# A change to a kernel

A Trainium2 kernel in Tile. Each change is traced through the code before it is run; then its result is given, and at the end why.

## The inputs

From the reference program:

~~~python
D_MODEL = 1024
BATCH = 1
SEQ = 512
DEPTH = 1
HEAD_DIM = 64
SSD_HEADS = 16
SSD_GROUPS = 2
SSD_STATE = 128
SSD_CONV = 4
SSD_CHUNK = 128
SSD_WIDTH = SSD_HEADS * HEAD_DIM
SSD_BC_WIDTH = SSD_GROUPS * SSD_STATE
SSD_XBC_WIDTH = SSD_WIDTH + 2 * SSD_BC_WIDTH
FOX_HEADS = 16
FOX_WIDTH = FOX_HEADS * HEAD_DIM
Q_BLOCK = 128
MIX_WIDTH = SSD_WIDTH + FOX_WIDTH
D_FF = 2816
FFN_CONV = 3
NORM_EPS = 1e-6
Z_END = SSD_WIDTH
XBC_END = Z_END + SSD_XBC_WIDTH
DT_END = XBC_END + SSD_HEADS
Q_END = DT_END + FOX_WIDTH
K_END = Q_END + FOX_WIDTH
V_END = K_END + FOX_WIDTH
IN_COLS = V_END + FOX_HEADS
PLE_DIM = 256
EPS = 1e-6
RET_HEADS = 4
RET_DK = 128
RET_DV = 128
RET_CHUNK = 128
SWA_HEADS = 8
SWA_KV_HEADS = 2
SWA_GROUP = SWA_HEADS // SWA_KV_HEADS
SWA_HD = 64
WINDOW = 128
N_GROUPS = 4
EXPERTS_PER_GROUP = 8
N_EXPERTS = N_GROUPS * EXPERTS_PER_GROUP
EXPERT_FF = 256
TOP_K = 2
RET_QK = RET_HEADS * RET_DK
RET_V = RET_HEADS * RET_DV
SWA_Q = SWA_HEADS * SWA_HD
def setup_inputs(seed=0):
    out = dict(first_inputs(seed))
    for name, value in second_inputs(seed + 1).items():
        if name != "x":
            out[name + "_2"] = value
    return out
def setup_inputs(seed=0):
    import zlib
    import numpy as np
    out = dict(_drawn_inputs(seed))
    spreads = {}
    factors = {'fox_q_norm_w': 6.348,
     'fox_k_norm_w': 5.681,
     'ffn_conv_b': 2.714,
     'mix_norm_g_2': 3.065,
     'ret_gn_g_2': 5.331,
     'ret_gn_b_2': 5.211,
     'q_norm_g_2': 8.0,
     'k_norm_g_2': 6.74,
     'attn_sinks_2': 115.165,
     'ffn_norm_g_2': 2.806,
     'b_router_group_2': 18.085,
     'b_router_expert_2': 6.475,
     'ple_gate_norm_g_2': 38.424,
     'ple_norm_g_2': 125.081}
    for name, (base, spread) in spreads.items():
        noise = np.random.default_rng([zlib.crc32(name.encode()), seed]).standard_normal(out[name].shape)
        drawn = base * np.exp(spread * noise) if base else spread * noise
        out[name] = jnp.asarray(drawn.astype(out[name].dtype))
    for name, factor in factors.items():
        out[name] = (out[name] * factor).astype(out[name].dtype)
    return out
~~~

## The kernel

This version passes the check below. Parts that the changes do not touch are left out, as marked.

~~~python
import math
from contextlib import ExitStack, contextmanager, nullcontext
import numpy as np
import concourse.bass as bass
import concourse.tile as tile
from concourse import mybir
F32 = mybir.dt.float32
F32R = mybir.dt.float32r
BF16 = mybir.dt.bfloat16
I32 = mybir.dt.int32
AF = mybir.ActivationFunctionType
OP = mybir.AluOpType
AX = mybir.AxisListType
PSUM = bass.MemoryType.PSUM
DRAM = bass.MemoryType.DRAM
T = 512
NT = 4
D = 1024
KB = 8
# ... lines 20 to 27 left out
N_EXP = 32
SLOTS = 64
# ... lines 30 to 37 left out
COMBINED = 30
# ... lines 39 to 77 left out
def _prepare(inp):
# ... lines 79 to 103 left out
    a["wpleg"] = _tiles_b(g["w_ple_gate_2"][0], 512)
# ... lines 105 to 119 left out
    rows = [
# ... lines 121 to 139 left out
class Chip:
    def __init__(self, tc, ctx, a, dbg=None):
# ... lines 142 to 144 left out
        self.const = ctx.enter_context(tc.tile_pool(name="const", bufs=1))
# ... lines 146 to 148 left out
        self.small = ctx.enter_context(tc.tile_pool(name="small", bufs=2))
        self.psum = ctx.enter_context(tc.tile_pool(name="psum", bufs=1, space=PSUM))
        self.dram = ctx.enter_context(tc.tile_pool(name="dram", bufs=1, space=DRAM))
    def name(self, s):
        self.n += 1
        return f"{s}_{self.n}"
    def acc(self):
        return self.psum.tile([128, 512], F32, name=self.name("acc"), tag="acc", bufs=4)
    def aux(self):
        return self.psum.tile([128, 512], F32, name=self.name("aux"), tag="aux", bufs=4)
    def sm(self, shape, dt=F32, tag=None, bufs=None, pool=None):
        return (pool or self.small).tile(shape, dt, name=self.name(tag), tag=tag, bufs=bufs)
    def split(self, hi, lo, src, engines="sv"):
        nc = self.nc
        if engines[0] == "s":
            nc.scalar.activation(hi, src, AF.Copy)
        else:
            nc.vector.tensor_copy(hi, src)
        (nc.vector if engines[1] == "v" else nc.gpsimd).tensor_tensor(lo, src, hi.bitcast(F32), op=OP.subtract)
# ... lines 168 to 170 left out
    def fetch(self, src, queue=None):
        raw = self.raw()
        (queue or self.nc.sync).dma_start(raw[:, :src.shape[-1]], src)
        return raw
# ... lines 175 to 186 left out
        self.raws, self.pairs = (_in_turn([(r[0], r[i]) for r in rings]) for i in (1, 2))
# ... lines 188 to 201 left out
        ps = self.acc()
        w = self.weights(src)
        for kb in range(k):
# ... lines 205 to 207 left out
    def proj_halves(self, xt, srcs, eat):
        ws = [self.weights(src) for src in srcs]
        ps = [self.acc() for _ in srcs]
        for half in range(2):
# ... lines 212 to 219 left out
    def proj_b(self, xt, src, eat, n=256):
        k = src.shape[-1] // n
        per = 1024 // n
        ws = []
# ... lines 224 to 226 left out
    def proj_bt(self, xt, srcs, eat, n=256, raws=()):
        k = srcs[0].shape[-1] // n
        per = 1024 // n
        raws = list(raws)
        ws = [[self.split_weights(raws.pop(0), "sg") if raws else self.weights(src[:, k0 * n:min(k, k0 + per) * n])
               for k0 in range(0, k, per)] for src in srcs]
        for tp in range(NT // 2):
            ps = [self.acc().rearrange("p (a b) -> p a b", a=2) for _ in srcs]
            for ti in range(2):
                t = 2 * tp + ti
                xb = _block(xt, t)
# ... lines 238 to 243 left out
    def proj_b_loaded(self, xt, wsel, k, eat, n=256):
# ... lines 245 to 253 left out
    def rsqrt(self, ss, scale, tag="rs", pool=None, more=None):
# ... lines 255 to 276 left out
    def row(self, key, pool, tag="row", t=None, queue=None):
# ... lines 278 to 282 left out
    def transpose(self, out, src, rows=128):
        self.nc.tensor.transpose(out, src, self.ident[:rows, :rows])
    def normalize(self, xt_, wrow, out, scratch, n=D):
        nc = self.nc
        ss = self.sm([128, 1], tag="nss")
# ... lines 288 to 307 left out
    def columns(self):
# ... lines 309 to 311 left out
        self.rows = self.const.tile([128, 108], F32, name="rows")
        nc.sync.dma_start(self.rows, a["rows"][:, :108].to_broadcast([128, 108]))
    def col(self, key, i=0, n=1):
        o = COLS_OFF[key][0] + i
        return self.cols[:, o:o + n]
# ... lines 317 to 320 left out
    return [pool.tile([128, k, T], F32R, name=c.name(tag + s), tag=tag + s, bufs=1) for s in "hl"]
def first_mixer(c, xt, zraws):
    tc, nc, a = c.tc, c.nc, c.a
    v, s, pe = nc.vector, nc.scalar, nc.tensor
    xpool = c.tc.alloc_tile_pool(name="x", bufs=1, side="right")
    mixs = [c.sm([128, KB, 128], tag=f"x{t}", pool=xpool) for t in range(NT)]
    fin = tc.alloc_tile_pool(name="foxin", bufs=1, side="right")
    zp = tc.alloc_tile_pool(name="z", bufs=1, side="right")
# ... lines 329 to 336 left out
    ps = c.acc()
    for kb in range(KB):
# ... lines 339 to 342 left out
    ps = c.aux()
    for t in range(NT):
        c.transpose(ps[:, t * 32:t * 32 + 32], dtT[:, t * 128:t * 128 + 128], 32)
    gate = zp.tile([128, NT, 32], F32, name="gate")
# ... lines 347 to 352 left out
    s.activation(u, u, AF.Exp, scale=-1.0)
# ... lines 354 to 371 left out
    ps = c.aux()
# ... lines 373 to 375 left out
    sums = c.dram.tile([2, 16, T], F32, name="sums")
    for i in range(2):
        ps = c.aux()
# ... lines 379 to 388 left out
    with tc.tile_pool(name="ssd", bufs=1) as p:
        nrow = c.row("n_ssd", p)
        for g in range(2):
# ... lines 392 to 446 left out
            for t in range(NT):
# ... lines 448 to 450 left out
                at = acs[:, t, hs]
# ... lines 452 to 492 left out
    with tc.tile_pool(name="fox", bufs=1) as p:
        offs = [0, 128, 384, 768]
        def scores(qs, kd, kl, ncum):
# ... lines 496 to 498 left out
            for t in range(NT):
# ... lines 500 to 505 left out
                ns = p.tile([128, T], F32, name=c.name("ns"), tag="ns", bufs=3)
# ... lines 507 to 543 left out
        for hg in range(4):
            qk = []
            for i in range(2):
                r = fin.tile([128, NT, 4, 64], F32, name=c.name("qk"), tag=f"qk{i}", bufs=2)
                ss = c.sm([128, NT, 4], tag="qss")
                def eat(tp, ps):
                    ps4 = ps.rearrange("p t (h d) -> p t h d", h=4)
                    sq = fin.tile([128, 2, 4, 64], F32, name=c.name("sq"), tag="sq", bufs=1)
                    s.activation(sq, ps4, AF.Square)
                    s.activation(r[:, 2 * tp:2 * tp + 2], ps4, AF.Copy)
                    v.tensor_reduce(ss[:, 2 * tp:2 * tp + 2], sq, axis=AX.X, op=OP.add)
# ... lines 555 to 599 left out
def add_product(c, x, xt, src, done=None):
    for n in range(2):
        c.proj_b(xt, src(n), residual(c, x, n))
    def eat(t, i, ps):
        o = x[t][:, 512 + i * 256:768 + i * 256]
        c.nc.vector.tensor_tensor(o, ps, o, op=OP.add)
        if i and done:
            done(t)
    c.proj_bt(xt, [src(2), src(3)], eat)
def residual(c, x, n):
    def eat(tp, ps):
        for ti in range(2):
            o = x[2 * tp + ti][:, n * 256:n * 256 + 256]
            c.nc.vector.tensor_tensor(o, ps[:, ti], o, op=OP.add)
    return eat
def resplit(c, xt, src, kbs):
    for kb in kbs:
        c.split(xt[0][:, kb, :], xt[1][:, kb, :], src[:, kb, :])
class Norm:
    def __init__(self, c, x, xt, w, work, tag="xn", bufs=3):
        self.c, self.x, self.xt, self.w = c, x, xt, w
        self.scratch = lambda: c.sm([128, D], tag=tag, bufs=bufs, pool=work)
    def block(self, t):
        xn = self.scratch()
        self.c.normalize(self.x[t], self.w, xn, xn)
        self.c.to_xt(xn, _block(self.xt, t))
# ... lines 626 to 632 left out
        for half in range(2):
# ... lines 634 to 663 left out
def second_mixer(c, x, xt, xtp, xpool, extra):
# ... lines 665 to 678 left out
    with tc.tile_pool(name="ret", bufs=1) as p:
# ... lines 680 to 722 left out
        def outputs(t, sc, state):
# ... lines 724 to 744 left out
            yg = p.tile([128, 4, 128], F32, name=c.name("ryg"), tag="ryg", bufs=2)
# ... lines 746 to 753 left out
        pled = ple_values(c, p)
# ... lines 755 to 759 left out
    with tc.tile_pool(name="swa", bufs=1) as p:
# ... lines 761 to 781 left out
        for src, ss, n, tg in ((kk, kss, 8, "kr"), (q, qss, 32, "qr2")):
# ... lines 783 to 786 left out
        nc.gpsimd.tensor_scalar(sqn, c.col("sqn"), 64 ** -0.5, None, op0=OP.mult)
        skn = c.col("skn")
        nsink = c.sm([128, 8], tag="nsink", bufs=1)
        nc.gpsimd.tensor_scalar(nsink, c.srow("sinks"), -1.0, None, op0=OP.mult)
        pk = c.aux()
# ... lines 792 to 795 left out
        for g in range(2):
            src = slice(64 * g, 64 * g + 64)
            for o in (0, 64):
                s.activation(kd[g][o:o + 64], pk[src], AF.Copy, scale=skn[src])
            for o in (0, 64):
                v.scalar_tensor_tensor(kl[g][o:o + 64], pk[src], skn[src], kd[g][src].bitcast(F32),
                                       op0=OP.mult, op1=OP.subtract)
        qs = []
        for pr in range(4):
            pq = c.aux()
            for t in range(NT):
                c.transpose(pq[:, t * 128:t * 128 + 128], q[:, t, 2 * pr:2 * pr + 2].rearrange("p h d -> p (h d)"))
            for i in range(2):
                hi, lo = slice(64 * i, 64 * i + 64), slice(64 - 64 * i, 128 - 64 * i)
                o = p.tile([128, T], F32R, name=f"sqs{2 * pr + i}")
                s.activation(o[hi], pq[hi], AF.Copy, scale=sqn[hi])
                v.scalar_tensor_tensor(o[lo], pq[hi], sqn[hi], o[hi].bitcast(F32), op0=OP.mult, op1=OP.subtract)
                qs.append(o)
        qp.release()
        def values(t, g, pb, nb):
            po = c.aux()
            for b in range(nb):
                pt = c.aux()
                for hh in range(4):
                    c.transpose(pt[:, hh * 128:hh * 128 + 128], pb[:, hh, b * 128:b * 128 + 128])
                pT = [p.tile([128, 512], F32R, name=c.name("spT"), tag="spT" + k, bufs=2) for k in "hl"]
                c.split(pT[0], pT[1], pt)
# ... lines 823 to 827 left out
            s.activation(tmp, p4[64:128], AF.Copy)
# ... lines 829 to 831 left out
        for t in range(NT):
            tb = slice(t * 128, t * 128 + 128)
            nk = 256 if t else 128
            k0 = (t - 1) * 128 if t else 0
            for g in range(2):
# ... lines 837 to 841 left out
                for hh in range(4):
                    h = 4 * g + hh
                    sc = c.aux()
                    pe.matmul(sc[:, :nk], qs[h][:, tb], kd[g][:, k0:k0 + nk], start=True, stop=False)
                    pe.matmul(sc[:, :nk], qs[h][:, tb], kl[g][:, k0:k0 + nk], start=False, stop=True)
                    ns = p.tile([128, 256], F32, name=c.name("sns"), tag="sns", bufs=5)
                    v.tensor_tensor_reduce(ns[:, :nk], sc[:, :nk], sbias[:, h * 256 + 256 - nk:h * 256 + 256],
                                           scale=-1.0, scalar=nsink[:, h:h + 1], op0=OP.add, op1=OP.min,
                                           accum_out=nm[:, hh:hh + 1])
                    s.activation(pb[:, hh, :nk], ns[:, :nk], AF.Exp, scale=-1.0, bias=nm[:, hh:hh + 1],
# ... lines 852 to 858 left out
                pending.append((t, g, pb, nk // 128))
# ... lines 860 to 869 left out
    with tc.tile_pool(name="merge", bufs=1) as p:
        for i in range(KB):
# ... lines 872 to 874 left out
        xr2, xs2 = ([p.tile([128, 4, T], F32R, name=n + k) for k in "hl"] for n in ("xr2", "xs2"))
        resplit(c, xr2, xr, range(4))
        resplit(c, xs2, xs, range(4))
        for i in range(KB // 2):
            w = c.weights(a["w_ret_o_2"][i])
            for j in range(2):
                f = 2 * i + j
                ps = c.acc()
                for kb in range(4):
                    o = slice(j * 512 + kb * 128, j * 512 + kb * 128 + 128)
                    c.mm3(ps, (w[0][:, o], w[1][:, o]), (xr2[0][:, kb, :], xr2[1][:, kb, :]), kb == 0, kb == 3)
                v.tensor_tensor(gsum[:, f], gsum[:, f], ps, op=OP.mult)
        for i in range(KB // 2):
            w = c.weights(a["w_swa_o_2"][i])
            for j in range(2):
# ... lines 890 to 892 left out
                ps = c.acc()
                for kb in range(4):
                    o = slice(j * 512 + kb * 128, j * 512 + kb * 128 + 128)
# ... lines 896 to 898 left out
        xt = _xt_tiles(c, xtp, "xt")
        resplit(c, xt, gsum, range(KB))
# ... lines 901 to 904 left out
    xpool = tc.alloc_tile_pool(name="x2", bufs=1, side="right")
# ... lines 906 to 911 left out
    routing.last(xt, [a["wout2"][n] for n in (2, 3)])
    return xpool, x, routing, pled
class Chunks:
# ... lines 915 to 918 left out
    def tile(self, dt=F32):
        pool, tag, n = self.rings[self.n % len(self.rings)]
        self.n += 1
        return pool.tile([128, 1024], dt, name=self.c.name("wc"), tag=tag, bufs=n)
    def fetch(self, src, queue=None):
        w = self.tile()
        (queue or self.c.nc.sync).dma_start(w, src)
        return w
class Pair:
    def __init__(self, c, p, rows, chunks, wgu, wdn, queue=None):
        self.c, self.p, self.n = c, p, len(wgu)
        fetch = lambda ws, i: [chunks.fetch(w[:, i * 1024:i * 1024 + 1024], queue) for w in ws]
        self.wu = [fetch(wgu, i) for i in range(4)]
        self.wd = [fetch(wdn, i) for i in range(2)]
        self.rows = rows.tile([64 * self.n, D], F32, name=c.name("ye"), tag="ye", bufs=2)
    def half(self, i):
        return slice(64 * i, 64 * i + 64)
    def up(self, xg):
        c, p, r = self.c, self.p, 64 * self.n
        ps = c.acc()
        for kb in range(KB):
            for i in range(self.n):
                c.nc.tensor.matmul(ps[self.half(i)], xg(kb, i), self.wu[kb // 2][i][:, kb % 2 * 512:kb % 2 * 512 + 512],
                                   start=kb == 0, stop=kb == KB - 1)
        self.hid = p.tile([r, 256], F32, name=c.name("hid"), tag="hid", bufs=2)
        c.nc.scalar.activation(self.hid, ps[:r, 0:256], AF.Silu)
        c.nc.vector.tensor_tensor(self.hid, self.hid, ps[:r, 256:512], op=OP.mult)
    def turn(self):
        c, p, r = self.c, self.p, 64 * self.n
        pt = c.aux()
        for j in range(2):
# ... lines 950 to 963 stand in the diff
def overflow(c, x, routing, slot, wt, extra, pled, out):
    tc, nc, a = c.tc, c.nc, c.a
    queue = nc.gpsimd
    v, s, pe = nc.vector, nc.scalar, nc.tensor
    iota = routing.cst[:, :256]
    rounds = nc.values_load(extra[0:1, 0:1], min_val=0, max_val=T // SLOTS - 1,
                            skip_runtime_bounds_check_because="the count of tokens bounds it")
    some = nc.values_load(extra[0:1, 1:2], min_val=0, max_val=1, skip_runtime_bounds_check_because="0 or 1")
    wgu, wdn = a["wgu"].rearrange("e p c -> (e p) c"), a["wdn"].rearrange("e p c -> (e p) c")
    with tc.For_i(0, some, 1):
        ring = c.more_ring(2, 5)
        p = tc.alloc_tile_pool(name="over", bufs=1)
        rel = p.tile([128, 2, NT], F32, name="rel")
        v.tensor_scalar(rel, slot, float(N_EXP * SLOTS), None, op0=OP.subtract)
        hf = [_hf_tile(c, routing.p, t) for t in range(NT)]
        w = c.row("n_ffn2", p, queue=queue)
        for t in range(NT):
            xi = c.sm([128, D], tag="x3", bufs=1, pool=p)
            queue.dma_start(xi, routing.xd[t * 128:t * 128 + 128])
            xn = c.sm([128, D], tag="x3n", bufs=1, pool=p)
            c.normalize(xi, w, xn, xn)
            c.split(hf[t][:, 0], hf[t][:, 1], xn)
        more_rounds(c, p, ring, x, hf, rel, wt, iota, wgu, wdn, rounds)
        xt = BlockTiles(c, routing.p)
        ple = p.tile([128, NT, D], F32, name="ople")
        r = []
        for t in range(NT):
            queue.dma_start(ple[:, t], pled[t])
            xn = c.sm([128, D], tag="x3n", bufs=1, pool=p)
            ss = c.sm([128, 1], tag="nss")
            s.activation(xn, x[t], AF.Square, accum_out=ss)
            r.append(c.rsqrt(ss, 1.0 / D, f"or{t}"))
            c.to_xt(x[t], xt(t))
        for n in range(2):
            w = [gate_weights(c, c.fetch(a["wpleg"][n][:, i * 1024:i * 1024 + 1024], queue), i) for i in range(4)]
            for t in range(NT):
                ps = c.acc()
                gate(c, ps, xt(t), w)
                g = c.sm([128, 512], tag="osg", bufs=2, pool=p)
                ns = slice(n * 512, n * 512 + 512)
                gated(c, g, ps, r[t], x[t][:, ns], ple[:, t, ns], out[t * 128:t * 128 + 128, ns], queue=queue)
        p.release()
        c.less_ring(ring)
def more_rounds(c, p, ring, x, hf, rel, wt, iota, wgu, wdn, rounds):
    tc, nc = c.tc, c.nc
    v, s, pe = nc.vector, nc.scalar, nc.tensor
    chunks = Chunks(c)
    chunks.add(ring, "wr", 2)
    chunks.add(ring, "wh", 5)
    with tc.For_i(0, rounds * N_EXP * SLOTS, N_EXP * SLOTS) as r:
        with tc.For_i(0, N_EXP, 1) as e:
            ohe = p.tile([128, NT, SLOTS], F32R, name="ohe")
            ohw = p.tile([SLOTS, NT, 128], F32, name="ohw")
            for t in range(NT):
                o = p.tile([128, 2, SLOTS], F32, name="ohe0")
                for k in range(2):
                    v.tensor_scalar(o[:, k], iota[:, :SLOTS], rel[:, k, t:t + 1], None, op0=OP.is_equal)
                v.tensor_tensor(ohe[:, t], o[:, 0], o[:, 1], op=OP.add)
                for k in range(2):
                    v.tensor_scalar(o[:, k], o[:, k], wt[:, k, t:t + 1], None, op0=OP.mult)
                v.tensor_tensor(o[:, 0], o[:, 0], o[:, 1], op=OP.add)
                ps = c.aux()
                c.transpose(ps[:SLOTS, :128], o[:, 0])
                s.copy(ohw[:, t], ps[:SLOTS, :128])
            v.tensor_scalar(rel, rel, float(SLOTS), None, op0=OP.subtract)
            xg = p.tile([128, KB, SLOTS], F32, name="xge")
            for kb in range(KB):
                ps = c.aux()
# ... lines 1032 to 1036 left out
            rows = bass.ds(e * 128, 128)
            ex = Pair(c, p, p, chunks, [wgu[rows]], [wdn[rows]], nc.gpsimd)
            ex.up(lambda kb, i: xg[:, kb])
            ex.turn()
            y = ex.down()
            for t in range(NT):
                for n in range(2):
                    ps = c.acc()
                    ns = slice(n * 512, n * 512 + 512)
                    pe.matmul(ps, ohw[:, t], y[:, ns], start=True, stop=True)
                    v.tensor_tensor(x[t][:, ns], x[t][:, ns], ps, op=OP.add)
def _hf_tile(c, p, t):
    return p.tile([128, 2, D], F32R, name=c.name("hf"), tag=f"hf{t}", bufs=1)
class BlockTiles:
    def __init__(self, c, p):
        self.make = lambda t: _hf_tile(c, p, t).rearrange("p x (k n) -> p x k n", k=KB)
        self.tiles = {}
# ... lines 1054 to 1057 left out
class Routing:
    def __init__(self, c, x):
# ... lines 1060 to 1063 left out
        self.ring = tc.alloc_tile_pool(name="ring2", bufs=1, side="right")
        self.rp = rp = tc.alloc_tile_pool(name="route", bufs=1, side="right")
# ... lines 1066 to 1069 left out
        self.wr = rp.tile([128, KB, 40], F32, name="wr")
        nc.sync.dma_start(self.wr, a["wr"].rearrange("p (k e) -> p k e", k=KB))
        v.tensor_tensor(self.wr, self.wr, c.col("n_ffn2", 0, KB)[:, :, None].to_broadcast([128, KB, 40]), op=OP.mult)
# ... lines 1073 to 1077 left out
        self.pl, self.rs, self.xn, self.ee, self.ss = {}, {}, {}, {}, self.sm([2, NT], "rss")
        self.xd = c.dram.tile([T, D], F32, name="x3d")
        self.strib = p.tile([128, 128], BF16, name="strib")
        v.tensor_tensor(self.strib, c.tri, c.ident, op=OP.subtract)
# ... lines 1082 to 1087 left out
        self.slot = c.small.tile([128, 2, NT], F32, name="slot", bufs=1)
    def sm(self, shape, tag, dt=F32):
        return self.rp.tile([128] + shape, dt, name=self.c.name(tag), tag=tag)
    def last(self, xt, srcs):
        c, x = self.c, self.x
        pe, v, s = c.nc.tensor, c.nc.vector, c.nc.scalar
        ws = [[self.split_chunk(c, src[:, k * 1024:k * 1024 + 1024], src is srcs[-1] and k) for k in range(2)] for src in srcs]
        hT, acc = {}, {}
        def turn(t, q):
            if t not in hT:
                hT[t] = self.rp.tile([128, KB, 128], F32, name=c.name("hT"), tag="hT", bufs=2)
            ps = c.aux()
            for j in range(4):
                c.transpose(ps[:, j * 128:j * 128 + 128], x[t][:, (q + j) * 128:(q + j + 1) * 128])
            s.copy(hT[t][:, q:q + 4], ps.rearrange("p (j t) -> p j t", j=4))
        def square(t, h):
            s.activation(self.hf[t][:, h, :512], x[t][:, h * 512:h * 512 + 512], AF.Square, accum_out=self.ss[:, h, t:t + 1])
        def logits(t, kbs=range(KB)):
            if kbs[0] == 0:
                self.pl[t] = c.aux()[:, :40]
            for kb in kbs:
                pe.matmul(self.pl[t], hT[t][:, kb], self.wr[:, kb], start=kb == 0, stop=kb == KB - 1)
        def product(t, i, kbs=range(KB)):
            if t % 2 == 0 and kbs[0] == 0:
                acc[i] = c.acc().rearrange("p (a b) -> p a b", a=2)
            for kb in kbs:
                w, o = ws[i][kb // 4], kb % 4 * 256
                c.mm3(acc[i][:, t % 2], tuple(h[:, kb, t * 128:t * 128 + 128] for h in xt),
                      (w[0][:, o:o + 256], w[1][:, o:o + 256]), kb == 0, kb == KB - 1)
            if kbs[-1] == KB - 1:
                o = x[t][:, 512 + i * 256:768 + i * 256]
                self.added = v.tensor_tensor(o, acc[i][:, t % 2], o, op=OP.add)
        first, rest = range(4), range(4, KB)
        with self.c.tc.manual_schedule(engines={mybir.EngineType.PE, mybir.EngineType.Activation}):
            product(0, 0)
            turn(0, 0)
# ... lines 1124 to 1132 left out
            turn(2, 0)
            square(2, 0)
            product(2, 0)
            turn(1, 4)
            square(1, 1)
            product(2, 1, first)
            logits(1)
            self.choose((0, 1))
            turn(3, 0)
            square(3, 0)
            product(2, 1, rest)
            self.scale(0)
            self.scale(1)
            product(3, 0)
            turn(2, 4)
            square(2, 1)
            product(3, 1, first)
            logits(2)
            self.choose((2,))
            self.scale(2)
            logits(3, first)
# ... lines 1154 to 1156 left out
            turn(3, 4)
            logits(3, rest)
            self.choose((3,))
            self.scale(3)
            self.rank((2,))
            self.rank((3,))
    def split_chunk(self, c, src, beside):
        if not beside:
            return c.weights(src)
        h, l = (self.ring.tile([128, 1024], F32R, name=c.name("wc"), tag="wc", bufs=RING2) for _ in "hl")
        c.split(h, l, c.fetch(src))
        return h, l
    def choose(self, ts):
        c, v = self.c, self.c.nc.vector
        n, tt = len(ts), slice(ts[0], ts[-1] + 1)
        rs = c.rsqrt(self.ss[:, 1, tt], 1.0 / D, f"rr{ts[0]}", self.rp, self.ss[:, 0, tt])
        for i, t in enumerate(ts):
            self.rs[t] = rs[:, i:i + 1]
            v.scalar_tensor_tensor(self.lg[:, t].rearrange("p g e -> p (g e)"), self.pl[t], self.rs[t], self.rb,
# ... lines 1176 to 1178 left out
        def top(k, vals):
            m, o = self.m[k][:, tt], self.o[k][:, tt]
            v.tensor_reduce(m, vals, axis=AX.X, op=OP.max)
# ... lines 1182 to 1184 left out
            v.scalar_tensor_tensor(flat(i), eidx[:, None, :8].to_broadcast([128, 5 * n, 8]), 64.0, flat(o),
                                   op0=OP.subtract, op1=OP.mult)
            im = sm([5], "tm")
            v.tensor_reduce(im, i, axis=AX.X, op=OP.min)
            v.tensor_tensor(o, i, im[:, :, :, None].to_broadcast([128, n, 5, 8]), op=OP.is_equal)
# ... lines 1190 to 1193 left out
        o.append(top(1, rest))
# ... lines 1195 to 1199 left out
        tmp, self.ee[ts[0]] = self.sm([2, n, 32], f"rtmp0{n}"), self.sm([2, n], f"ree{ts[0]}")
        v.tensor_tensor(tmp, oh, eidx[:, None, None, :].to_broadcast([128, 2, n, 32]), op=OP.mult)
        v.tensor_reduce(self.ee[ts[0]], tmp, axis=AX.X, op=OP.add)
    def rank(self, ts):
        c, n, tt = self.c, len(ts), slice(ts[0], ts[-1] + 1)
        v, pe = c.nc.vector, c.nc.tensor
        ps = c.aux()[:, :n * 32].rearrange("p (t e) -> p t e", t=n)
        for i, t in enumerate(ts):
# ... lines 1208 to 1213 left out
        v.tensor_reduce(rk, tmp, axis=AX.X, op=OP.add)
        v.tensor_copy(ri, rk)
        slot = self.slot[:, :, tt]
        v.scalar_tensor_tensor(slot, self.ee[ts[0]], float(SLOTS), rk, op0=OP.mult, op1=OP.add)
        v.tensor_scalar(ri, ri, 6, None, op0=OP.logical_shift_right)
        v.scalar_tensor_tensor(slot, ri, float((N_EXP - 1) * SLOTS), slot, op0=OP.mult, op1=OP.add)
    def scale(self, t):
        if t < SPLIT:
            self.halve(t)
        else:
            self.xn[t] = self.rp.tile([128, D], F32, name=self.c.name("xn"), tag="xn", bufs=NT - SPLIT)
            self.c.nc.scalar.activation(self.xn[t], self.x[t], AF.Copy, scale=self.rs[t])
    def halve(self, t):
        x, h, rs = self.x[t], self.hf[t], self.rs[t]
        self.c.nc.scalar.activation(h[:, 0], x, AF.Copy, scale=rs)
        self.c.nc.vector.scalar_tensor_tensor(h[:, 1], x, rs, h[:, 0].bitcast(F32), op0=OP.mult, op1=OP.subtract)
def experts(c, x, routing, xtp, pled, out):
    tc, nc, a = c.tc, c.nc, c.a
    v, s, pe = nc.vector, nc.scalar, nc.tensor
    p, rp, hf, slot, both = routing.p, routing.rp, routing.hf, routing.slot, routing.both
    iota = routing.cst[:, :256]
# ... lines 1235 to 1238 left out
    def onehot(oq, t, s4):
        o = op.tile([128, 256], F32, name=c.name("oht"), tag="oht", bufs=1)
        v.tensor_scalar(o, iota, s4[:, 0, t:t + 1], None, op0=OP.is_equal)
        return v.scalar_tensor_tensor(oq[:, t], iota, s4[:, 1, t:t + 1], o, op0=OP.is_equal, op1=OP.add)
    def gather(ps, oq, kbs, ts, whole=()):
        for j, kb in enumerate(kbs):
            ks = slice(kb * 128, kb * 128 + 128)
            for t in ts:
# ... lines 1247 to 1259 left out
    for t in range(NT):
        for kb in range(0, KB, 2):
            if t == 0:
                parts.append(part(c.acc()))
            gather(parts[kb // 2], oq, (kb, kb + 1), (t,), whole)
    ring3 = tc.alloc_tile_pool(name="ring3", bufs=1)
    moe, p0 = p, tc.alloc_tile_pool(name="exp0", bufs=1)
    chunks = Chunks(c)
    chunks.add(routing.ring, "wc", RING2)
    chunks.add(ring3, "wc", RING3)
    for k, n in zip("rhl", (RING[0], RING[1], RING[1])):
        chunks.add(c.base, "w" + k, n)
    def slots4(q):
        s4 = c.sm([128, 2, NT], tag="s4")
        v.tensor_scalar(s4, slot, float(256 * q), None, op0=OP.subtract)
        return s4
    def xg_tile(q):
        return (p if q % 2 else p0).tile([128, KB, 4, 64], F32, name=c.name("xg"), tag="xg", bufs=1)
    def onehots(q):
        s4 = slots4(q)
        oq = onehot_tile()
        for t in range(NT):
            onehot(oq, t, s4)
        return oq, q
    def dispatch(oq, xg, kb, ps=None):
        if ps is None:
            ps = part(c.aux())
            gather(ps, oq, (kb, kb + 1), range(NT))
        for j in range(2):
            xk, pk, g = xg[:, kb + j], ps[:, j].rearrange("p (e n) -> p e n", e=4), c.col("n_ffn2", kb + j)
            if kb % 4:
                s.activation(xk, pk, AF.Copy, scale=g)
            else:
                r = v.tensor_scalar(xk, pk, g, None, op0=OP.mult)
        return r if kb % 4 == 0 else None
# ... lines 1295 to 1411 stand in the diff
    later = ExitStack()
    later.enter_context(tc.issue_after(taken.ins))
    for t in whole:
        routing.halve(t)
    sm, (m1, m2) = routing.sm, routing.m
    pr5 = sm([NT, 5, 8], "pr5")
    v.tensor_tensor(pr5, routing.lg, m1[:, :, :, None].to_broadcast([128, NT, 5, 8]), op=OP.subtract)
    s.activation(pr5, pr5, AF.Exp)
    p1, p2 = sm([NT, 5], "p1"), sm([NT, 5], "p2")
    v.tensor_reduce(p1, pr5, axis=AX.X, op=OP.add)
    v.reciprocal(p1, p1)
    v.tensor_tensor(p2, m2, m1, op=OP.subtract)
    s.activation(p2, p2, AF.Exp)
    v.tensor_tensor(p2, p2, p1, op=OP.mult)
    sel, pk = sm([2, NT, 4], "sel"), sm([2, NT], "pk")
    for k, m in enumerate((p1, p2)):
        v.tensor_tensor(sel[:, k], m[:, :, 1:], routing.o[0][:, :, 0, 0:4], op=OP.mult)
    v.tensor_reduce(pk, sel, axis=AX.X, op=OP.add)
# ... lines 1430 to 1433 left out
    wt = c.small.tile([128, 2, NT], F32, name="wt", bufs=1)
    sloti = c.small.tile([128, 2, NT], I32, name="sloti", bufs=1)
    v.tensor_tensor(wt, pk, den[:, None, :].to_broadcast([128, 2, NT]), op=OP.mult)
    pc = c.aux()
    for t in range(NT):
        pe.matmul(pc[:, :32], routing.onesb, both[:, t], start=t == 0, stop=t == NT - 1)
    routing.counts = op.tile([128, N_EXP], F32, name="counts")
    v.tensor_copy(routing.counts, pc[:, :32])
    cmax = sm([1], "rcmax")
    v.tensor_reduce(cmax, pc[:, :32], axis=AX.X, op=OP.max)
# ... lines 1444 to 1450 left out
    c.dbg("wt", wt)
    rows = COMBINED * SLOTS
    ydram = c.ydram
    first = c.small.tile([128, 2, NT], F32, name="first", bufs=1)
    v.tensor_scalar(first, slot, float(rows), None, op0=OP.is_lt)
    v.tensor_tensor(first, first, wt, op=OP.mult)
    v.tensor_copy(sloti, slot)
    num, occ = (op.tile([128, N_EXP // 2], F32, name=k) for k in ("num", "occ"))
    pn = c.aux()[:, :1]
# ... lines 1460 to 1462 left out
    for i in range(2):
        h = slice(64 * i, 64 * i + 64)
        v.tensor_scalar(occ[h], counts[h, i], float(64 * i), num[h, 0:1], op0=OP.add, op1=OP.is_gt)
    v.tensor_scalar(num, iota[:, :N_EXP // 2], 128.0, num[:, 0:1], op0=OP.mult, op1=OP.add)
    v.scalar_tensor_tensor(num, num, -float(FAR), occ, op0=OP.add, op1=OP.mult)
    rowi = op.tile([128, N_EXP // 2], I32, name="rowi")
    v.tensor_scalar(rowi, num, float(FAR), None, op0=OP.add)
    xrow = op.tile([128, NT], F32, name="xrow")
    v.tensor_scalar(xrow, iota[:, :NT], 128.0, pn, op0=OP.mult, op1=OP.add)
    v.tensor_copy(occ[:, 0:1], extra[:, 1:2])
    v.scalar_tensor_tensor(xrow, xrow, -float(FAR), occ[:, 0:1].to_broadcast([128, NT]), op0=OP.add, op1=OP.mult)
    xrowi = op.tile([128, NT], I32, name="xrowi")
    v.tensor_scalar(xrowi, xrow, float(FAR), None, op0=OP.add)
    for t in range(NT):
        scatter(routing.xd, xrowi[:, t:t + 1], x[t], T)
    nxt = onehots(1)
    later.close()
    rp.release()
    p = tc.alloc_tile_pool(name="exp", bufs=1)
    ring4 = tc.alloc_tile_pool(name="ring4", bufs=1)
    chunks.add(ring4, "wc", RING4)
    with tc.manual_schedule(engines={mybir.EngineType.PE}):
        for e in range(0, N_EXP, 2):
            q, e4 = divmod(e, 4)
# ... lines 1487 to 1504 stand in the diff
                yg = [_hf_tile(c, moe, t).bitcast(F32) for t in range(NT)]
                for t in range(NT):
                    for k in range(2):
                        nc.gpsimd.indirect_dma_start(out=yg[t][:, k], out_offset=None, in_=ydram[:, :],
                                                     in_offset=bass.IndirectOffsetOnAxis(ap=sloti[:, k, t:t + 1], axis=0),
                                                     bounds_check=rows - 1, oob_is_err=False)
    with tc.manual_schedule(engines={mybir.EngineType.PE, mybir.EngineType.Activation, mybir.EngineType.DVE, mybir.EngineType.Pool}):
        tail()
    for pool in (ring4, p, p0, ring3, op):
        pool.release()
    routing.ring.release()
    overflow(c, x, routing, slot, wt, extra, pled, out)
    moe.release()
def ple_values(c, p):
    nc, a = c.nc, c.a
    v, s = nc.vector, nc.scalar
    pled = c.dram.tile([NT, 128, D], F32, name="pled")
    w = c.row("n_ple", p)
    hi, lo = (w.rearrange("p (k t) -> p k t", k=2) for w in c.weights(a["pT"]))
    ws = [c.weights(a["wple"][kb]) for kb in range(2)]
    for t in range(NT):
        tb = slice(t * 128, t * 128 + 128)
        o = p.tile([128, D], F32, name=c.name("ple"), tag="ple", bufs=2)
        sq = c.sm([128, 2], tag="pss")
        ss = c.sm([128, 1], tag="pss1")
        for n in range(2):
            ns = slice(n * 512, n * 512 + 512)
            ps = c.acc()
            for kb in range(2):
                c.mm3(ps, (hi[:, kb, tb], lo[:, kb, tb]), (ws[kb][0][:, ns], ws[kb][1][:, ns]), kb == 0, kb == 1)
            s.activation(o[:, ns], ps, AF.Copy)
            s.activation(ps, ps, AF.Square, accum_out=sq[:, n:n + 1])
        v.tensor_reduce(ss, sq, axis=AX.X, op=OP.add)
        r = c.rsqrt(ss, 1.0 / D, "pr")
        nc.gpsimd.tensor_tensor(o, o, w, op=OP.mult)
        s.activation(o, o, AF.Copy, scale=r)
        nc.gpsimd.dma_start(pled[t], o)
    return pled
def gate_weights(c, raw, i, hl=None):
    h, l = hl or c.split_tiles()
    for j in range(2):
        o, g = slice(j * 512, j * 512 + 512), c.col("n_pleg", i % 4 * 2 + j)
# ... lines 1547 to 1555 stand in the diff
def gated(c, g, ps, r, x, ple, out, eng=None, queue=None):
    nc = c.nc
    nc.scalar.activation(g, ps, AF.Sigmoid, scale=r)
    (eng or nc.gpsimd).tensor_tensor(g, g, ple, op=OP.mult)
    nc.vector.tensor_tensor(g, g, x, op=OP.add)
    (queue or nc.sync).dma_start(out, g)
def emit(tc, a, out, dbg=None, stop=None):
    with ExitStack() as ctx:
        c = Chip(tc, ctx, a, dbg)
        nc = c.nc
        xin = []
        x0 = tc.alloc_tile_pool(name="x0", bufs=1, side="right")
        for t in range(NT):
            xin.append(c.sm([128, D], tag="xin", bufs=NT, pool=x0))
            nc.sync.dma_start(xin[t], a["x"][t * 128:t * 128 + 128])
            if t == 0:
                c.setup()
                w = c.row("n_mix", x0)
                raws = [c.fetch(a["wz"][0, :, 0:1024])]
                c.columns()
                raws.append(c.fetch(a["wz"][0, :, 1024:2048]))
        xtp = tc.alloc_tile_pool(name="xt", bufs=1)
        xt = _xt_tiles(c, xtp, "xt")
# ... lines 1579 to 1583 left out
        mixs, mixf, xpool, mixf_pool = first_mixer(c, xt, raws)
        xt = _xt_tiles(c, xtp, "xt")
        for t in range(NT):
            tb = slice(t * 128, t * 128 + 128)
            c.split(xt[0][:, :, tb], xt[1][:, :, tb], mixs[t])
# ... lines 1589 to 1596 left out
        xt = _xt_tiles(c, xf, "xf")
        resplit(c, xt, mixf, range(KB))
        norm = Norm(c, x, _xt_tiles(c, xtp, "xt"), c.row("n_ffn", work), work)
        add_product(c, x, xt, lambda n: a["wout"][n, :, 2048:], norm.block)
# ... lines 1601 to 1605 left out
        xt, extra = ffn(c, x, norm.xt, lambda: Norm(c, x, _xt_tiles(c, xtp, "xt"), c.row("n_mix2", work), work))
# ... lines 1607 to 1609 left out
        xpool, x, routing, pled = second_mixer(c, x, xt, xtp, xpool, extra)
        for t in range(NT):
            c.dbg("x3", x[t], t)
        experts(c, x, routing, xtp, pled, out)
# ... lines 1614 to 1626 left out
~~~

## The check

Each version is built for the chip and then run in the instruction-level simulator with its race detector on. The run must end, and the outputs must be finite and agree with the reference within bounds. A version can fail by a data race, a semaphore race, a deadlock, NaN or inf, wrong values, a read of memory that it has not written, or a refusal by the build. The simulator fills memory that was never written with NaN and refuses most reads of bytes that still belong to an earlier tile. Tile gives a tile its slot at its first write; tiles of one tag take their slots in the order in which the code first writes them, while other ready work may be reordered; a deadlock over slots is found when the kernel is built.

## Change 1, to the kernel above

~~~diff
--- before.py
+++ after.py
@@ -950,14 +950,17 @@
             c.transpose(pt[:, j * r:j * r + r], self.hid[:, j * 128:j * 128 + 128], r)
         self.hT = p.tile([128, 2, r], F32, name=c.name("hT"), tag="hT", bufs=2)
         c.nc.vector.tensor_copy(self.hT, pt[:, :2 * r].rearrange("p (j n) -> p j n", j=2))
+    def products(self, halves=False):
+        c = self.c
+        ps = [c.acc() for _ in range(2)]
+        for j, n in sorted(((j, n) for j in range(2) for n in range(2)), key=lambda jn: jn[::-1] if halves else jn):
+            for i in range(self.n):
+                c.nc.tensor.matmul(ps[n][self.half(i)], self.hT[:, j, self.half(i)],
+                                   self.wd[j][i][:, n * 512:n * 512 + 512], start=j == 0, stop=j == 1)
+        return ps
     def down(self):
         c, r = self.c, 64 * self.n
-        ps = [c.acc() for _ in range(2)]
-        for j in range(2):
-            for n in range(2):
-                for i in range(self.n):
-                    c.nc.tensor.matmul(ps[n][self.half(i)], self.hT[:, j, self.half(i)],
-                                       self.wd[j][i][:, n * 512:n * 512 + 512], start=j == 0, stop=j == 1)
+        ps = self.products()
         c.nc.scalar.activation(self.rows[:, :512], ps[0][:r], AF.Copy)
         c.nc.vector.tensor_copy(self.rows[:, 512:], ps[1][:r])
         return self.rows
@@ -1295,117 +1298,120 @@
     def scatter(out, at, src, n):
         nc.gpsimd.indirect_dma_start(out=out[:, :], out_offset=bass.IndirectOffsetOnAxis(ap=at, axis=0), in_=src,
                                      in_offset=None, bounds_check=n - 1, oob_is_err=False)
-    def turned(oT, w):
+    def weighted():
         s4 = slots4(7)
-        sums = p.tile([128, NT], F32, name="wsum")
+        ow, o2 = (p.tile([128, n, 128], F32, name=name) for name, n in (("ohw", NT), ("ohw2", 1)))
         for t in range(NT):
-            o = [p.tile([128, 128], F32, name=c.name("ohw"), tag=tag, bufs=1) for tag in ("ohw", "ohw2")]
-            for k in range(2):
-                v.tensor_scalar(o[k], iota[:, 128:], s4[:, k, t:t + 1], wt[:, k, t:t + 1], op0=OP.is_equal, op1=OP.mult)
-            v.tensor_tensor(o[0], o[0], o[1], op=OP.add)
-            ps = c.aux()
-            c.transpose(ps[:, :128], o[0])
-            v.tensor_scalar(oT[:, t * 128:t * 128 + 128], ps[:, :128], 0.0, None, op0=OP.is_gt)
-            v.tensor_reduce(sums[:, t:t + 1], ps[:, :128], axis=AX.X, op=OP.add)
-        v.tensor_reduce(w, sums, axis=AX.X, op=OP.add)
+            for k, o in enumerate((ow[:, t], o2[:, 0])):
+                v.tensor_scalar(o, iota[:, 128:], s4[:, k, t:t + 1], wt[:, k, t:t + 1], op0=OP.is_equal, op1=OP.mult)
+            v.tensor_tensor(ow[:, t], ow[:, t], o2[:, 0], op=OP.add)
+        return ow
+    def turned(ow, oT, w):
+        ps = c.aux()
+        for t in range(NT):
+            c.transpose(ps[:, t * 128:t * 128 + 128], ow[:, t])
+        v.tensor_scalar(oT, ps, 0.0, None, op0=OP.is_gt)
+        v.tensor_reduce(w, ps, axis=AX.X, op=OP.add)
+    def fetch_gate(i, queue=None):
+        return chunks.fetch(a["wpleg"][i // 4][:, i % 4 * 1024:i % 4 * 1024 + 1024], queue)
     def tail():
-        y = last.rows
         xt = BlockTiles(c, moe)
         junk = op.tile([128, D], F32, name="junk", tag="ohq", bufs=1)
-        raws, w, pairs, r = [], [], {}, {}
-        def fetch(i):
-            raws.append(chunks.fetch(a["wpleg"][i // 4][:, i % 4 * 1024:i % 4 * 1024 + 1024], nc.sync if i < 4 else nc.scalar))
-        def split(i):
-            w.append(gate_weights(c, raws[i], i, [chunks.tile(F32R) for _ in "hl"]))
-        def half(n):
+        w, pairs, r = {i: [chunks.tile(F32R) for _ in "hl"] for i in range(4)}, {}, {}
+        def high(i):
+            if i not in w:
+                w[i] = [chunks.tile(F32R) for _ in "hl"]
+            for j in range(2):
+                o = slice(j * 512, j * 512 + 512)
+                s.activation(w[i][0][:, o], raws[i][:, o], AF.Copy, scale=c.col("n_pleg", i % 4 * 2 + j))
+        def low(i):
+            for j in range(2):
+                o = slice(j * 512, j * 512 + 512)
+                v.scalar_tensor_tensor(w[i][1][:, o], raws[i][:, o], c.col("n_pleg", i % 4 * 2 + j),
+                                       w[i][0][:, o].bitcast(F32), op0=OP.mult, op1=OP.subtract)
+        def half(n, ps):
             ns = slice(n * 512, n * 512 + 512)
-            s.activation(yh[:, ns], y[:, ns], AF.Copy, scale=ws)
-            v.scalar_tensor_tensor(yl[:, ns], y[:, ns], ws, yh[:, ns].bitcast(F32), op0=OP.mult, op1=OP.subtract)
+            s.activation(yh[:, ns], ps, AF.Copy, scale=ws)
+            v.scalar_tensor_tensor(yl[:, ns], ps, ws, yh[:, ns].bitcast(F32), op0=OP.mult, op1=OP.subtract)
         def pair(t):
             pairs[t] = []
             for n in range(2):
-                ps = c.aux()
+                ps = c.acc() if t == 2 else c.aux()
                 for k, yk in enumerate((yh, yl)):
                     pe.matmul(ps, late[:, t * 128:t * 128 + 128], yk[:, n * 512:n * 512 + 512], start=k == 0, stop=k == 1)
                 pairs[t].append(ps)
-        def gathered(t, k, on_pool):
-            yk, wk = yg[t][:, k], first[:, k, t:t + 1]
-            if on_pool:
-                s.activation(yk, yk, AF.Copy, scale=wk)
-                nc.gpsimd.tensor_tensor(x[t], x[t], yk, op=OP.add)
-            else:
-                v.scalar_tensor_tensor(x[t], yk, wk, x[t], op0=OP.mult, op1=OP.add)
+        def gathered(t, k):
+            v.scalar_tensor_tensor(x[t], yg[t][:, k], first[:, k, t:t + 1], x[t], op0=OP.mult, op1=OP.add)
         def end(t):
             for n, ps in enumerate(pairs[t]):
                 ns = slice(n * 512, n * 512 + 512)
                 v.tensor_tensor(x[t][:, ns], x[t][:, ns], ps, op=OP.add)
         def turn(t):
             c.to_xt(x[t], xt(t))
+        def block(t):
+            for k in range(2):
+                gathered(t, k)
+            end(t)
+            turn(t)
         def squares(ts):
             ss = c.sm([128, len(ts)], tag="gss")
             for i, t in enumerate(ts):
                 s.activation(junk, x[t], AF.Square, accum_out=ss[:, i:i + 1])
+            return ss
+        def roots(ts, ss):
             rs = c.rsqrt(ss, 1.0 / D, "gr")
             r.update({t: rs[:, i:i + 1] for i, t in enumerate(ts)})
-        def logits(t, n, between=lambda: None):
+        def logits(t, n, at=(), between=lambda: None):
             ps = c.aux() if n else c.acc()
-            gate(c, ps, xt(t), w[4 * n:4 * n + 4], between)
+            gate(c, ps, xt(t), [w[4 * n + i] for i in range(4)], between, at)
             return ps
-        def eat(ps, t, o, n=512, eng=None):
+        def eat(ps, t, o, n=512):
             ns = slice(o, o + n)
             pool, tag, bufs = (p, "ye", 2) if t % 2 else (p if t else p0, "xg", 1)
             g = pool.tile([128, n], F32, name=c.name("g"), tag=tag, bufs=bufs)
-            gated(c, g, ps, r[t], x[t][:, ns], ple[t][:, ns], out[t * 128:t * 128 + 128, ns], eng)
-        for i in range(4):
-            fetch(i)
+            gated(c, g, ps, r[t], x[t][:, ns], ple[t][:, ns], out[t * 128:t * 128 + 128, ns], v)
         last.turn()
-        split(0)
-        last.down()
-        for n in range(2):
-            half(n)
+        high(0)
+        low(0)
+        rows = last.products(True)
+        half(0, rows[0])
+        gathered(0, 0)
+        half(1, rows[1])
+        gathered(0, 1)
+        high(1)
         pair(0)
-        gathered(0, 0, False)
-        split(1)
-        gathered(1, 0, True)
-        gathered(0, 1, False)
+        pair(1)
         end(0)
-        split(2)
-        gathered(2, 0, True)
-        pair(1)
         turn(0)
-        split(3)
-        gathered(1, 1, False)
-        end(1)
-        gathered(2, 1, True)
-        for k in range(2):
-            gathered(3, k, True)
-        for i in range(4):
-            fetch(4 + i)
-        ple = [chunks.fetch(pled[t], nc.scalar) for t in range(NT)]
-        ps = {0: logits(0, 0, lambda: turn(1))}
         pair(2)
-        end(2)
-        split(4)
-        ps[1] = logits(1, 0, lambda: turn(2))
+        low(1)
+        for i in (2, 3):
+            high(i)
+            low(i)
+        ps = {0: logits(0, 0)}
+        block(1)
         pair(3)
-        end(3)
-        split(5)
-        ps[2] = logits(2, 0, lambda: turn(3))
-        split(6)
-        split(7)
-        squares((0, 1))
-        squares((2, 3))
-        for t in range(2):
-            eat(ps[t], t, 0)
+        for i in range(4, 8):
+            raws.append(fetch_gate(i, s))
+        ple = [chunks.fetch(pled[t], s) for t in range(NT)]
+        ps[1] = logits(1, 0, (6,), lambda: block(2))
+        ss = [squares((0, 1))]
+        ps[2] = logits(2, 0, (4,), lambda: block(3))
+        ss.append(squares((2, 3)))
+        for i in range(4, 8):
+            high(i)
+            low(i)
         ps[3] = logits(3, 0)
-        for t in range(2, NT):
+        for i in range(2):
+            roots((2 * i, 2 * i + 1), ss[i])
+        for t in range(NT):
             eat(ps[t], t, 0)
         for t in range(NT - 1):
             eat(logits(t, 1), t, 512)
         for o in (0, 256):
             pl = c.acc()[:, :256]
-            gate(c, pl, xt(NT - 1), w[4:], o=o, n=256)
-            eat(pl, NT - 1, 512 + o, 256, v)
+            gate(c, pl, xt(NT - 1), [w[4 + i] for i in range(4)], o=o, n=256)
+            eat(pl, NT - 1, 512 + o, 256)
     cur, taken = (oq, xg_tile(0)), None
     for kb in range(0, KB, 2):
         taken = dispatch(*cur, kb, parts[kb // 2]) or taken
@@ -1487,18 +1493,23 @@
             if e4 == 0 and q < 7:
                 nxt = (nxt if q == 0 else onehots(q + 1))[0], xg_tile(q + 1)
             last = Pair(c, p0, p, chunks, [a["wgu"][e + i] for i in range(2)], [a["wdn"][e + i] for i in range(2)])
+            if e + 2 == N_EXP:
+                raws = [fetch_gate(i) for i in range(4)]
             last.up(lambda kb, i: cur[1][:, kb, e4 + i])
             if q < 7:
                 dispatch(*nxt, 2 * e4)
             if e == 28:
                 late, yh, yl = (chunks.tile(F32R) for _ in range(3))
                 ws = p.tile([128, 1], F32, name="wslot")
-                turned(late[:, :T], ws)
+            if e == 24:
+                ow = weighted()
             if e < COMBINED:
                 last.turn()
                 if q < 7:
                     dispatch(*nxt, 2 * e4 + 2)
                 scatter(ydram, rowi[:, e // 2:e // 2 + 1], last.down(), rows)
+            if e == 28:
+                turned(ow, late[:, :T], ws)
             if e4 == 2:
                 cur = nxt
             if e + 2 == COMBINED:
@@ -1547,9 +1558,9 @@
         c.nc.scalar.activation(h[:, o], raw[:, o], AF.Copy, scale=g)
         c.nc.vector.scalar_tensor_tensor(l[:, o], raw[:, o], g, h[:, o].bitcast(F32), op0=OP.mult, op1=OP.subtract)
     return h, l
-def gate(c, ps, xb, w, between=lambda: None, o=0, n=512):
+def gate(c, ps, xb, w, between=lambda: None, at=(), o=0, n=512):
     for kb in range(KB):
-        if kb == KB // 2:
+        if kb in at:
             between()
         wk, ns = w[kb // 2], slice(kb % 2 * 512 + o, kb % 2 * 512 + o + n)
         c.mm3(ps, (xb[0][:, kb], xb[1][:, kb]), (wk[0][:, ns], wk[1][:, ns]), kb == 0, kb == KB - 1)
~~~

### Trace

1. The hunks, in order.
- `products`: the down matmuls are split out of `down`. They take two `acc` banks, and `halves` reorders (j, n).
- `weighted`/`turned`: `ow` [128,4,128] and `o2` [128,1,128] in pool `exp`, tag `s4`, and one `aux` bank for four transposes that write `late` and `ws`.
- `fetch_gate`, `high`, `low`: chunk-ring tiles, with `raws` now built in the loop.
- `half`: reads PSUM in place of `last.rows`.
- `pair(2)`: moves to `acc`.
- `gathered`: VectorE only; `eat`: the multiply by `ple` always on VectorE. `squares` and `roots` are separated (tags `gss`, `gr`). The tail is reordered.
- Expert loop: four gate fetches at e=30, `weighted` at e=24, `turned` at the end of e=28.
- `gate`: new parameter `at`.

2. `products`. With `halves` false the key is (j, n), which gives the old order. With it true the order is (0,0), (1,0), (0,1), (1,1). Two groups share bank `ps[n]`, so can one `start` clear the other's bits? `half(0)` is partitions 0-63 and `half(1)` is 64-127. The Trainium skill, "PSUM — Partial Sum Buffer", states that a first matmul clears bits only in the quadrants it writes. That page forbids disjoint partitions inside one quadrant, and 64 is a quadrant boundary. Each half gets `start` at j=0 and accumulates at j=1, so the sums are right.

3. `weighted` at e=24 (q=6, e4=0). `onehots(7)` takes one `s4` tile and `weighted` a second, against `bufs=2` of `small`. `s4 = slot - 1792` compared with `iota[:, 128:]` selects slots 1920..2047, which are experts 30 and 31 and match `rows` = 30·64 = 1920. `wt` is written before the loop. For t=0..3, `ow[:, t]` and `o2[:, 0]` are written before the add reads them. Is the literal name "ohw" a clash with `more_rounds`? That function traces `name="ohe0"` four times in its `t` loop, so repeated names build. In pool `exp` the weighting tiles grow from 1040 to 2560 bytes per partition. The ring constants are left out, so no total can be formed.

4. `turned` at e=28. Four fp32 transposes fill columns 0..511 of one bank and nothing accumulates there. Both readers are VectorE with a single PSUM input. `oT` is `late[:, :T]`, [128,512]. The reduce of [128,512] along X gives [128,1], the shape of `ws`. With q=7 no `dispatch` holds an `aux` tile. `late` and `ws` are written before the tail reads them.

5. Names. `raws`, `late`, `ws` and `last` are locals of `experts`, bound before `tail()` runs. `rows` inside `tail` is assigned before its first use. `logits(t, n, at, between)` passes `between, at` in the order `gate` declares. `overflow` calls `gate` with neither. `w[4..7]` are created by `high` before any `logits(t, 1)`.

6. `half`. `last.n` = 2, so all 128 partitions of `rows[n]` are written. ScalarE reads the bank, then VectorE reads it again: is that a collision? The VectorE instruction also reads `yh[:, ns]`, the ScalarE output, so it waits for it. It has one PSUM tensor input, with `ws` as an SBUF pointer scalar, which is legal. `last.rows` is now declared and never written, and the old `y = last.rows` read is gone. A tile gets a slot at its first write, so this one takes no `ye` slot.

7. `acc` count, 4 slots, with four engines in program order.
- `products` takes 2, freed by the two `half` calls.
- `pair(2)` takes 2.
- `logits(0,0)` makes 3 and `logits(1,0)` makes 4.
- At kb=6, `block(2)` runs `end(2)`, whose matmuls were issued earlier, leaving 2.
- `logits(2,0)` makes 3 and `logits(3,0)` makes 4.
- The four `eat` calls free all of them before the two final `c.acc()`.
The peak is exactly 4.

8. `aux` count, 4 slots.
- `last.turn` frees its tile at the copy.
- `pair(0)` and `pair(1)` make 4.
- `end(0)` frees 2 before `turn(0)`.
- `block(1)` frees the rest before `turn(1)`.
- `pair(3)` holds 2 across `turn(2)`, and `end(3)` precedes `turn(3)`.
`to_xt` is left out. Every turn finds at least 2 free `aux` slots and 1 free `acc` slot, which is what the old `turn(0)` and `turn(3)` had. Transposes issued inside an open gate group land in another live tile, hence in another bank.

9. Chunk ring, numbered from the e=28 pair. That pair is 0-11, `late`/`yh`/`yl` are 12-14, the e=30 pair is 15-26, raws are 27-30, `w0..3` are 31-38, raws 4-7 are 39-42, `ple` is 43-46, and `w4..7` are 47-54. The old code produces the same numbers, so every tile keeps its tag. First writes run 31, 32, 13, 14, 33..38, unchanged. Can the ScalarE fetches wait on a slot freed by a later instruction? They now follow `pair(3)`, which frees 12-14, so fewer tiles are held than before. `w0..3` stay live across `low(7)` in both versions. The fetches 27-30 are traced before `last.up`, but `up` reads none of them, so a wait there forms no cycle.

10. The residual. `x[0]` gets `gathered(0,0)`, `gathered(0,1)`, `end(0)`, `turn(0)`. Blocks 1, 2 and 3 each get the same four steps once, before `logits(1,0)`, `logits(2,0)` and `logits(3,0)` respectively. `xt(t)` shares tag `hf{t}`, `bufs=1`, with `yg[t]`, and the last read `gathered(t, 1)` precedes `turn(t)` every time. The bytes of `yg` that are read and their writer, the indirect DMA, are untouched. The removed ScalarE and GpSimd path carried only dependencies that Tile derives again. `low(1)`, `low(2)` and `low(3)` precede `logits(0,0)`.

11. Statistics. `squares((0,1))` follows `block(1)`, and `squares((2,3))` follows `block(3)`, which runs at kb=4 of `logits(2,0)`. Two `gss` tiles are live against 2 slots until `roots` reads them. `roots` fills `r[0..3]` before the first `eat`, with two `gr` results. `rsqrt` is left out. The `g` tiles come from p0 `xg`, `ye`, p `xg` and `ye`, and each is freed by its output DMA. Multiplying by `ple` on VectorE has both inputs at partition 0.

12. Weighing. No fault follows from the printed lines. Two points stay open for the build: the about 1,500 extra bytes in `exp` and the unused `rows` tile. The riskiest new access is `logits(1,0)` taking the fourth `acc` slot while `pair(2)` is live. It is closed by `ps[1] = logits(1, 0, (6,), lambda: block(2))`, which frees two slots before `logits(2,0)` asks for one. The version is expected to pass.

Verdict before the run: it passes the check (chance of passing: 77 in 100).

### Result

The version passed the check. It also gave the right result on a Trainium2 chip.

## Why change 1 passed

A near version deadlocked:

~~~text
DeadlockException: Deadlock detected!
Tile wc_2341_14604 (needed by I-14691, InstTensorScalarPtr from kernel.py::1330) is waiting for a slot of tag 'wc' of pool 'ring2' (bufs=15); all of that tag's slots are held by wc_2303_14481, wc_2304_14482, wc_2305_14483, wc_2331_14571, wc_2334_14597, wc_2335_14598, wc_2336_14599, wc_2337_14600, wc_2338_14601, wc_2339_14602, wc_2340_14603, wc_2355_14667, wc_2356_14668, wc_2357_14669, wc_2358_14670.
If the tiles on a line above must be live at the same time, raise bufs= for their tag or give some of them another tag.
  line 1636, in kernel: with tile.TileContext(nc) as tc:
~~~

From that version to this one:

~~~diff
--- before.py
+++ after.py
@@ -1313,6 +1313,6 @@
         v.tensor_scalar(oT, ps, 0.0, None, op0=OP.is_gt)
         v.tensor_reduce(w, ps, axis=AX.X, op=OP.add)
-    def fetch_gate(i):
-        return chunks.fetch(a["wpleg"][i // 4][:, i % 4 * 1024:i % 4 * 1024 + 1024])
+    def fetch_gate(i, queue=None):
+        return chunks.fetch(a["wpleg"][i // 4][:, i % 4 * 1024:i % 4 * 1024 + 1024], queue)
     def tail():
         xt = BlockTiles(c, moe)
@@ -1385,9 +1385,4 @@
         turn(0)
         pair(2)
-        ple = [chunks.tile() for _ in range(NT)]
-        for i in range(4, 8):
-            raws.append(fetch_gate(i))
-        for t in range(NT):
-            nc.sync.dma_start(ple[t], pled[t])
         low(1)
         for i in (2, 3):
@@ -1397,4 +1392,7 @@
         block(1)
         pair(3)
+        for i in range(4, 8):
+            raws.append(fetch_gate(i, s))
+        ple = [chunks.fetch(pled[t], s) for t in range(NT)]
         ps[1] = logits(1, 0, (6,), lambda: block(2))
         ss = [squares((0, 1))]
~~~

The near version failed in the chunk ring, tag `wc` of pool `ring2` (bufs=15). The rule comes from the check and the message: a tile takes its slot at its first write, and tiles of one tag are first written in code order.

The near version fetched eight more tiles (`raws[4]` to `raws[7]` and four of `ple`) just before `low(1)`, and by the message four of them hold slots of this tag. The message lists 3 + 1 + 7 + 4 = 15 holders. By name order these are likely `late`/`yh`/`yl` (wc_2303 to wc_2305), `raws[3]` (wc_2331), seven gate-weight tiles (wc_2334 to wc_2340) and the `ple` tiles (wc_2355 to wc_2358). The waiter wc_2341 is then likely `w[3][1]`, written by the `scalar_tensor_tensor` of `low(3)`, the sixteenth tile.

No holder can leave. `raws[3]` is read by `low(3)` itself. `late`/`yh`/`yl` are last read by `pair(3)`, which TensorE issues under `manual_schedule` after `logits(0, 0)`, and that needs `w[3][1]`. The weights and `ple` have their last reads later still.

The same `low(3)` stands in the passing version. There `raws.append(fetch_gate(i, s))` and `ple = [chunks.fetch(pled[t], s) for t in range(NT)]` come after `low(3)` and `pair(3)`. Of those holders only 3 + 1 + 7 = 11 exist when it writes, so it gets a slot. The repair also moves the fetches from the sync queue to ScalarE's; the move without that change, and placing the fetches between `low(3)` and `pair(3)`, were not run.

The trace in hindsight. Step 9 decided it: the first writes of the weight tiles keep their order, and the later fetches "now follow `pair(3)`, which frees 12-14". It argued by comparison with the old code, because `RING2` and `Chunks.add` are left out, and it asked only whether a fetch could wait, not whether an early fetch could starve `low`. Step 12 ranked the fourth `acc` slot as riskiest; the near run points to the `wc` ring. Steps 3, 8 and 11 rested on left-out lines (ring constants, `to_xt`, `rsqrt`). The result settles both open doubts: the about 1,500 extra bytes in `exp` fit, and the unwritten `last.rows` tile builds.

To carry over. When a fetch into a shared-tag ring moves in a manually scheduled Tile block, count the tag's live tiles against `bufs` at every first write that follows it. Where all slots are held, check that at least one holder's last access does not depend on the tile that would wait.
